# A change to a kernel

A Trainium2 kernel in raw Bass. Each change is traced through the code before it is run; then its result is given, and at the end why.

## The inputs

From the reference program:

~~~python
D_MODEL = 1024
BATCH = 1
SEQ = 2048
DEPTH = 1
GRID_W = 64
CTX_LEN = 256
RET_HEAD_DIM = 128
RET_WIDTH = D_MODEL // 2
RET_HEADS = RET_WIDTH // RET_HEAD_DIM
RET_CHUNK = 128
RET_EPS = 1e-5
ROPE_BASE = 10000.0
RWKV_HEAD_DIM = 64
RWKV_WIDTH = D_MODEL // 2
RWKV_HEADS = RWKV_WIDTH // RWKV_HEAD_DIM
DECAY_LORA = 64
ICLR_LORA = 64
GATE_LORA = 128
RWKV_EPS = 64e-5
N_EXPERTS = 16
EXPERT_FF = 1024
CAPACITY_FACTOR = 2
N_MOD = 6
NORM_EPS = 1e-6
STATE_SIZES = (RET_WIDTH, RET_WIDTH, RWKV_WIDTH, RWKV_WIDTH, DECAY_LORA, ICLR_LORA)
QUERY_SIZES = (RET_WIDTH, RET_WIDTH, RWKV_WIDTH, GATE_LORA, 2 * D_MODEL)
STATE_COLS = sum(STATE_SIZES)
IN_COLS = STATE_COLS + sum(QUERY_SIZES)
SHIFT_STATE_COLS = 2 * RWKV_WIDTH + DECAY_LORA + ICLR_LORA
SHIFT_QUERY_COLS = RWKV_WIDTH + GATE_LORA
SHIFT_COLS = SHIFT_STATE_COLS + SHIFT_QUERY_COLS
kernel_name = 'hybrid_retention_rwkv7_ecmoe_dit_layer'
_drawn_inputs = setup_inputs
def setup_inputs(seed: int = 0) -> dict:
    key = jax.random.key(seed)
    ks = iter(jax.random.split(key, 32))
    f32 = jnp.float32
    def nrm(shape, scale):
        return scale * jax.random.normal(next(ks), shape, f32)
    L, D = DEPTH, D_MODEL
    ret_init = jnp.log(-jnp.log1p(-(2.0 ** (-5.0 - jnp.arange(RET_HEADS, dtype=f32)))))
    return {
        'x': nrm((BATCH, SEQ, D), 1.0),
        'c': nrm((BATCH, D), 1.0),
        'ctx': nrm((BATCH, CTX_LEN, D), 1.0),
        'c_ctx': nrm((D,), 1.0),
        'w_mod': nrm((L, D, N_MOD * D), 0.5 * D ** -0.5),
        'b_mod': nrm((L, N_MOD * D), 0.02),
        'norm_g': 1.0 + nrm((L, 4, D), 0.05),
        'w_in': nrm((L, D, IN_COLS), D ** -0.5),
        'ret_log_decay': ret_init[None, None, :] + nrm((L, 2, RET_HEADS), 0.1),
        'ret_gn_g': 1.0 + nrm((L, RET_WIDTH), 0.05),
        'rwkv_mu': jax.random.uniform(next(ks), (L, 2, SHIFT_COLS), f32, 0.0, 0.5),
        'rwkv_k_k': 0.85 + nrm((L, RWKV_WIDTH), 0.05),
        'rwkv_k_a': 1.0 + nrm((L, RWKV_WIDTH), 0.05),
        'rwkv_r_k': nrm((L, RWKV_WIDTH), 0.1),
        'rwkv_w0': jax.random.uniform(next(ks), (L, 2, RWKV_WIDTH), f32, -6.0, 0.0),
        'rwkv_w2': nrm((L, 2, DECAY_LORA, RWKV_WIDTH), 0.5 * DECAY_LORA ** -0.5),
        'rwkv_a0': nrm((L, 2, RWKV_WIDTH), 0.1),
        'rwkv_a2': nrm((L, 2, ICLR_LORA, RWKV_WIDTH), ICLR_LORA ** -0.5),
        'rwkv_g2': nrm((L, GATE_LORA, RWKV_WIDTH), GATE_LORA ** -0.5),
        'rwkv_ln_g': 1.0 + nrm((L, RWKV_WIDTH), 0.05),
        'rwkv_ln_b': nrm((L, RWKV_WIDTH), 0.02),
        'w_br_ret': nrm((L, RET_WIDTH, D), RET_WIDTH ** -0.5),
        'w_br_rwkv': nrm((L, RWKV_WIDTH, D), RWKV_WIDTH ** -0.5),
        'w_out': nrm((L, D, D), D ** -0.5),
        'w_router': nrm((L, D, N_EXPERTS), D ** -0.5),
        'w_gate': nrm((L, N_EXPERTS, D, EXPERT_FF), D ** -0.5),
        'w_up': nrm((L, N_EXPERTS, D, EXPERT_FF), D ** -0.5),
        'w_down': nrm((L, N_EXPERTS, EXPERT_FF, D), EXPERT_FF ** -0.5),
    }
def setup_inputs(seed=0):
    import zlib
    import numpy as np
    out = dict(_drawn_inputs(seed))
    spreads = {}
    factors = {'rwkv_ln_b': 7.867, 'rwkv_a0': 3.592, 'rwkv_w2': 2.667}
    for name, (base, spread) in spreads.items():
        noise = np.random.default_rng([zlib.crc32(name.encode()), seed]).standard_normal(out[name].shape)
        drawn = base * np.exp(spread * noise) if base else spread * noise
        out[name] = jnp.asarray(drawn.astype(out[name].dtype))
    for name, factor in factors.items():
        out[name] = (out[name] * factor).astype(out[name].dtype)
    return out
~~~

## The kernel

This version passes the check below. Parts that the changes do not touch are left out, as marked.

~~~python
from contextlib import ExitStack
import numpy as np
import concourse.bass as bass
from concourse import mybir
F32 = mybir.dt.float32
F32R = mybir.dt.float32r
BF16 = mybir.dt.bfloat16
I32 = mybir.dt.int32
U32 = mybir.dt.uint32
ALU = mybir.AluOpType
ACT = mybir.ActivationFunctionType
AX = mybir.AxisListType
P = 128
# ... lines 14 to 17 left out
NT = TOK // P
CT = CTX // P
RH, RD = 4, 128
WH, WD = 8, 64
HALF = 512
# ... lines 23 to 29 left out
Z_RK, Z_RV, Z_K, Z_V, Z_WA, Z_GD, Z_RQ, Z_R, Z_RG, Z_MG = 0, 4, 8, 12, 16, 17, 18, 22, 26, 30
# ... lines 31 to 97 left out
def rwkv_chunks(nc, T, hold):
    C, HC, NG, GH, LEV, B = P, 64, 2, 4, 5, 4
    SLABS = 2 * NT
    LAST = SLABS - 1
    with Room(nc, "rwc") as room:
# ... lines 103 to 120 left out
        AR = [sb(f"AR{u}", [P, 4, 2, C]) for u in range(B)]
# ... lines 122 to 128 left out
        H = [sb(f"H{d}", [P, 4, WD]) for d in range(2)]
        Hb = [sb(f"Hb{d}", [P, 4, 2, WD]) for d in range(2)]
        fl = sb("fl", [P, 2, 4])
        F = [sb(f"F{u}", [P, 2, 4, WD]) for u in range(B)]
# ... lines 133 to 136 left out
        PB = [room.ps(f"PB{t}", [P, 512]) for t in range(2)]
        MB, RB = (XB, TP), (EB, PB[0])
# ... lines 139 to 141 left out
        side = lambda s: slice(HC * s, HC * s + HC)
        turn_of = lambda j, t: t if j % 2 == 0 else 1 - t
        exists = lambda j: 0 <= j < SLABS
        const_in, scan_in, low_ok, zero_ok, copy_ok = [sem(n) for n in ("const_in", "scan_in", "low_ok", "zero_ok", "copy_ok")]
        lds, lws, low_in = [[sem(f"{n}{d}") for d in range(2)] for n in ("lds", "lws", "low_in")]
        N = dict(um=1, am=1, m1=2, trm=3, bonm=1, t0m=2, xm=2 * LEV, tm=2 * LEV, ttm=LEV, em=2, gm=6, rhm0=1, rhm1=1, uum0=1, uum1=1, ym0=1, ym1=1, sm0=1, sm1=1,
                 m1d=4, xb0=2, tt0=2, xd=2 * LEV, ed=2, erc=2, gd=6, hadd0=1, hadd1=1, hup0=1, hup1=1,
                 scan=1, kd1=1, dd=1, kd2=1, dd2=1, bd=1, fld=1, dld=1, betad=1, kappad=1,
                 atb=2, tbc=2 * LEV, ttc=LEV - 1, t32=2, tt32=1, sgu=1, asg=1, eal=1, erho=1, ebk=1, fex=1, trc=3, bonc=1,
                 rhc0=1, rhc1=1, uc0=1, uc1=1, yc0=1, yc1=1, al=1, rho=1, bonp=1, imt=2, tth=1)
        S = {n: sem(n) for n in N}
# ... lines 153 to 156 left out
        def at(name, j, k=None):
            return N[name] * j + (N[name] if k is None else k) + START
# ... lines 159 to 162 left out
        def _(sp):
# ... lines 164 to 183 left out
            def store_rows(j, t):
                s = turn_of(j, t)
                sp.wait_ge(S[f"yc{t}"], at(f"yc{t}", j))
                sp.dma_start(T["y"][j % 2, ds(slab_at(j) + HC * s, HC), :], yo[t][side(1 - s), :]).then_inc(y_out[t], 16)
# ... lines 188 to 191 left out
            for s in range(2):
                sp.dma_start(first[side(s), :, :], T["first"][0:HC, :, 0:HC]).then_inc(const_in, 16)
                sp.dma_start(quad[side(s), :, :, :], T["quad"][0:HC, :, :, 0:HC]).then_inc(const_in, 16)
                sp.dma_start(level[side(s), :, :, :], T["level"][0:HC, :, 0:LEV, 0:HC]).then_inc(const_in, 16)
# ... lines 196 to 198 left out
            for h in range(SLABS + 3):
                if h + 2 < SLABS:
                    for n in ("am", "kd1", "kd2", "bd", "al", "rho", "bonp", "trm"):
                        sp.wait_ge(S[n], at(n, h))
                    load(h + 2)
                if h < SLABS:
# ... lines 205 to 209 left out
                if h == SLABS - 6:
# ... lines 211 to 216 left out
                    with nc.allow_non_contiguous_dma("decays of a head pair over the halves of the partitions, channel parameters over partitions"):
# ... lines 218 to 223 left out
            for t in range(2):
                sp.wait_ge(y_out[t], 16 * SLABS + START)
            sp.wait_ge(b_out, 16 * SLABS + START)
        @block.gpsimd
        def _(gp):
# ... lines 229 to 236 left out
            for d in range(2):
                gp.memset(Hb[d][:, :, :, :], 0.0)
# ... lines 239 to 241 left out
            def bonus(j):
                gp.wait_ge(lds[j % 2], 16 * NLD * (j // 2 + 1) + START)
                gp.wait_ge(S["kd2"], at("kd2", j))
# ... lines 245 to 247 left out
            def alpha(j):
# ... lines 249 to 251 left out
                gp.tensor_tensor(AR[j % B][:, :, 0, :], ld[j % 2]["kkn"][:, :, :], e_al[:, :, :], ALU.mult).then_inc(S["al"], 1)
            def rho(j):
                gp.wait_ge(S["erho"], at("erho", j))
                gp.tensor_tensor(AR[j % B][:, :, 1, :], ld[j % 2]["rS"][:, :, :], e_rho[:, :, :], ALU.mult).then_inc(S["rho"], 1)
# ... lines 256 to 270 left out
            for h in range(SLABS):
# ... lines 272 to 279 left out
        def _(act):
            cp = lambda out, in_, n: act.activation(out, in_, ACT.Copy).then_inc(S[n], 1)
            def decays(j):
                act.wait_ge(S["um"], at("um", j))
                if j:
                    act.wait_ge(S["dd2"], at("dd2", j - 1))
                act.activation(sg[:, :, :], f4(PB[1]), ACT.Sigmoid).then_inc(S["sgu"], 1)
            def learning(j):
# ... lines 288 to 290 left out
                act.activation(av[:, :, :], f4(PB[1]), ACT.Sigmoid).then_inc(S["asg"], 1)
# ... lines 292 to 309 left out
            def carry(j):
                act.wait_ge(S["fld"], at("fld", j))
                if j >= B:
                    act.wait_ge(S["hup0"], at("hup0", j - B))
                act.activation(F[j % B][:, :, :, :], fl[:, :, :, None].to_broadcast([P, 2, 4, WD]), ACT.Exp, scale=-DEC).then_inc(S["fex"], 1)
# ... lines 315 to 319 left out
            def turned(j, k):
                act.wait_ge(S["trm"], at("trm", j, k + 1))
                if j >= B:
                    act.wait_ge(S["sm1"], at("sm1", j - B))
                dst, src = ((v_t, TTP), (beta_t, XB[0]), (kappa_t, XB[1]))[k]
                cp(dst[j % B][:, :], src[:, :], "trc")
# ... lines 326 to 336 left out
                    cp(Tb[:, g, :, :], h4(TP[g]), "tbc")
                if l:
                    act.wait_ge(S["ttm"], at("ttm", j, l))
                    cp(TTb[:, :, :, :].rearrange("p g h c -> p (g h c)"), TTP[:, :], "ttc")
            def right_side(j, t):
                z = side(turn_of(j, t))
                act.wait_ge(S[f"rhm{t}"], at(f"rhm{t}", j))
                cp(R[t][z, :], PB[t][z, :], f"rhc{t}")
            def solved(j, t):
                z = side(turn_of(j, t))
                act.wait_ge(S[f"uum{t}"], at(f"uum{t}", j))
                cp(U[t][z, :], PB[t][z, :], f"uc{t}")
            def outputs(j, t):
                z = side(1 - turn_of(j, t))
                act.wait_ge(S[f"ym{t}"], at(f"ym{t}", j))
                if j:
                    act.wait_ge(y_out[t], 16 * j + START)
                cp(yo[t][z, :], PB[t][z, :], f"yc{t}")
            def inverses(j):
                for g in range(NG):
                    act.wait_ge(S["tm"], at("tm", j, 2 * LEV - 1 + g))
                    if j:
                        act.wait_ge(S["em"], at("em", j - 1, g + 1))
                        act.wait_ge(S["imt"], at("imt", j - 1, g + 1))
                    cp(T32[:, g, :, :], h4(TP[g]), "t32")
                act.wait_ge(S["ttm"], at("ttm", j))
                if j:
                    act.wait_ge(S["gd"], at("gd", j - 1))
                    act.wait_ge(S["tth"], at("tth", j - 1))
                cp(TT32[:, :, :, :].rearrange("p g h c -> p (g h c)"), TTP[:, :], "tt32")
            decays(0)
            learning(0)
            scale_bk(0)
            scale_al(0)
            scale_rho(0)
            carry(0)
            act.wait_ge(const_in, 16 * NCONST + START)
            act.activation(ident2b[:, :], ident2[:, :], ACT.Copy).then_inc(copy_ok, 1)
            act.activation(firstb[:, :, :], first[:, :, :], ACT.Copy).then_inc(copy_ok, 1)
            for g in range(NG):
                coupling(0, g)
            for k in range(3):
                turned(0, k)
            decays(1)
            learning(1)
            bonus(0)
            copies(0, 0)
            for h in range(SLABS + 2):
                n, inverting, prepare = h + 1, h < SLABS, h + 1 < SLABS
                if exists(h - 2):
                    right_side(h - 2, 1)
                if inverting:
                    copies(1, h)
                if exists(h - 2):
                    solved(h - 2, 1)
                if prepare:
                    scale_bk(n)
                if inverting:
                    copies(2, h)
                if prepare:
                    scale_al(n)
                if exists(h - 1):
                    right_side(h - 1, 0)
                if inverting:
                    copies(3, h)
                if prepare:
                    scale_rho(n)
                if exists(h - 2):
                    outputs(h - 2, 1)
                if exists(h - 1):
                    solved(h - 1, 0)
                if inverting:
                    copies(4, h)
                if prepare:
                    carry(n)
                if inverting:
                    inverses(h)
                if prepare:
                    coupling(n, 0)
                if exists(h - 1):
                    outputs(h - 1, 0)
                if h + 2 < SLABS:
                    decays(h + 2)
                if prepare:
                    coupling(n, 1)
                    for k in range(3):
                        turned(n, k)
                if prepare:
                    copies(0, n)
                if h + 2 < SLABS:
                    learning(h + 2)
                if prepare:
                    bonus(n)
        @block.vector
        def _(ve):
            tt = ve.tensor_tensor
            def running(j):
                ve.wait_ge(S["sgu"], at("sgu", j))
                if j:
                    ve.wait_ge(S["dld"], at("dld", j - 1))
                ve.tensor_tensor_scan(L[:, :, :].rearrange("p q t -> p (q t)"), scanm[:, :, :].rearrange("p q t -> p (q t)"),
                                      sg[:, :, :].rearrange("p q t -> p (q t)"), 0.0, ALU.mult, ALU.add).then_inc(S["scan"], 1)
            def key1(j):
                ve.wait_ge(lds[j % 2], 16 * NLD * (j // 2 + 1) + START)
                ve.wait_ge(S["asg"], at("asg", j))
                if j:
                    ve.wait_ge(S["bonp"], at("bonp", j - 1))
                ve.scalar_tensor_tensor(kd[:, :, :], av[:, :, :], -1.0, ld[j % 2]["kka"][:, :, :], ALU.add, ALU.mult).then_inc(S["kd1"], 1)
            def centred(j):
                ve.wait_ge(S["scan"], at("scan", j))
                if j:
                    for n in ("ebk", "eal", "erho"):
                        ve.wait_ge(S[n], at(n, j - 1))
                tt(halves(D), halves(L), halves(L)[:, :, :, 31:32].to_broadcast([P, 4, 2, HC]), ALU.subtract).then_inc(S["dd"], 1)
            def key2(j):
                ve.wait_ge(S["kd1"], at("kd1", j))
                tt(kd[:, :, :], kd[:, :, :], ld[j % 2]["kS"][:, :, :], ALU.add).then_inc(S["kd2"], 1)
            def exclusive(j):
                ve.wait_ge(S["dd"], at("dd", j))
                tt(D2[:, :, :], D[:, :, :], sg[:, :, :], ALU.subtract).then_inc(S["dd2"], 1)
            def removal(j):
                ve.scalar_tensor_tensor(bb[:, :, :], av[:, :, :], -1.0, ld[j % 2]["kkn"][:, :, :], ALU.mult, ALU.mult).then_inc(S["bd"], 1)
            def carried(j):
                d = j % 2
                upto, after = halves(L)[:, :, :, 31], halves(D)[:, :, :, HC - 1]
                enter, leave = (upto, after) if d == 0 else (after, upto)
                s, o = turn_of(j, 0), turn_of(j, 1)
                if j:
                    ve.wait_ge(S["fex"], at("fex", j - 1))
                if j >= 2:
                    ve.wait_ge(S["dld"], at("dld", j - 2))
                tt(fl[:, 0, :], enter[:, :, s], dl[d][:, :], ALU.add)
                tt(fl[:, 1, :], enter[:, :, o], leave[:, :, s], ALU.add).then_inc(S["fld"], 1)
                ve.wait_ge(S["fld"], at("fld", j))
                ve.tensor_copy(dl[d][:, :], leave[:, :, o]).then_inc(S["dld"], 1)
            def scaled(j):
                ve.wait_ge(S["ebk"], at("ebk", j))
                ve.wait_ge(S["bd"], at("bd", j))
                if j:
                    ve.wait_ge(S["trm"], at("trm", j - 1))
                tt(beta[:, :, :], bb[:, :, :], e_bk[:, :, :], ALU.mult).then_inc(S["betad"], 1)
                tt(kappa[:, :, :], kd[:, :, :], e_bk[:, :, :], ALU.mult).then_inc(S["kappad"], 1)
            def masked(j, z):
                ve.wait_ge(S["m1"], at("m1", j, z + 1))
                if j >= B:
                    ve.wait_ge(S["ym1"], at("ym1", j - B))
                for o in range(2):
                    tt(BK[j % B][:, GH * z + o:GH * z + o + 3:2, :, :].rearrange("p q k c -> p q (k c)"),
                       MB[z][o][:, :].rearrange("p (q m) -> p q m", q=2),
                       quad[:, j % 2, :, :].rearrange("p k c -> p (k c)")[:, None, :].to_broadcast([P, 2, 4 * HC]), ALU.mult).then_inc(S["m1d"], 1)
            def seeds(j, g):
                ve.wait_ge(S["atb"], at("atb", j, g + 1))
                if j:
                    ve.wait_ge(S["ttm"], at("ttm", j - 1))
                tt(Xb[:, g, :, :], ATb[:, g, :, :], firstb[:, j % 2, None, :].to_broadcast([P, GH, HC]), ALU.mult).then_inc(S["xb0"], 1)
                ve.wait_ge(S["xb0"], at("xb0", j, g + 1))
                tt(TTb[:, g, :, :], Xb[:, g, :, :], ident2b[:, None, :].to_broadcast([P, GH, HC]), ALU.add).then_inc(S["tt0"], 1)
            def levels(l, j):
                for g in range(NG):
                    ve.wait_ge(S["xm"], at("xm", j, 2 * l + g + 1))
                    tt(Xb[:, g, :, :], h4(XB[g]), level[:, j % 2, l, None, :].to_broadcast([P, GH, HC]), ALU.mult).then_inc(S["xd"], 1)
            def errors(j, g):
                ve.wait_ge(S["em"], at("em", j, g + 1))
                ve.wait_ge(S["imt"], at("imt", j, g + 1))
                tt(Er[:, g, :, :], h4(RB[g]), ImT[:, g, :, :], ALU.add).then_inc(S["ed"], 1)
            def rounded_error(j, g):
                ve.wait_ge(S["ed"], at("ed", j, g + 1))
                ve.tensor_copy(ErH[:, g, :, :], Er[:, g, :, :]).then_inc(S["erc"], 1)
            def refine(r, j, g):
                ve.wait_ge(S["gm"], at("gm", j, 2 * r + g + 1))
                tt(Gr[j % 2][:, g, :, :], h4(RB[g]), TT32[:, g, :, :], ALU.add).then_inc(S["gd"], 1)
            def state(j, t):
                d = j % 2
                u, k = (j, 1) if t == 0 else (j + 2, 0)
                ve.wait_ge(S[f"sm{t}"], at(f"sm{t}", j))
                hb = Hb[d][:, :, :, :]
                for o in range(2):
                    r = side(o)
                    ins = tt(H[d][r, :, :], EB[r, 0:256].rearrange("p (q c) -> p q c", q=4), hb[r, :, o, :], ALU.add)
                ins.then_inc(S[f"hadd{t}"], 1)
                ve.wait_ge(S["fex"], at("fex", u))
                ve.wait_ge(S[f"hadd{t}"], at(f"hadd{t}", j))
                for o in range(2):
                    r = side(o)
                    ins = tt(Hb[d][r, :, o, :], H[d][r, :, :], F[u % B][r, k, :, :], ALU.mult)
                ins.then_inc(S[f"hup{t}"], 1)
            ve.wait_ge(scan_in, 16 + START)
            running(0)
            for part in (key1, centred, key2, exclusive, removal):
                part(0)
            ve.wait_ge(zero_ok, 1 + START)
            carried(0)
            scaled(0)
            ve.wait_ge(const_in, 16 * NCONST + START)
            ve.wait_ge(copy_ok, 2 + START)
            for z in range(2):
                masked(0, z)
            for g in range(NG):
                seeds(0, g)
            running(1)
            for h in range(SLABS + 2):
                n, inverting, prepare = h + 1, h < SLABS, h + 1 < SLABS
                if inverting:
                    levels(0, h)
                if exists(h - 1):
                    refine(1, h - 1, 0)
                    refine(1, h - 1, 1)
                if prepare:
                    centred(n)
                if inverting:
                    levels(1, h)
                if prepare:
                    exclusive(n)
                if exists(h - 1):
                    refine(2, h - 1, 0)
                    refine(2, h - 1, 1)
                if prepare:
                    key1(n)
                if inverting:
                    levels(2, h)
                if prepare:
                    key2(n)
                if exists(h - 2) and exists(h):
                    state(h - 2, 1)
                if inverting:
                    levels(3, h)
                if prepare:
                    removal(n)
                    scaled(n)
                    carried(n)
                if inverting:
                    levels(4, h)
                if prepare:
                    masked(n, 0)
                if exists(h - 1):
                    state(h - 1, 0)
                if prepare:
                    masked(n, 1)
                    for g in range(NG):
                        seeds(n, g)
                if inverting:
                    for g in range(NG):
                        errors(h, g)
                        rounded_error(h, g)
                    refine(0, h, 0)
                    refine(0, h, 1)
                if h + 2 < SLABS:
                    running(h + 2)
        @block.tensor
        def _(pe):
            mm = pe.matmul
            def decays(j):
                d = j % 2
                pe.wait_ge(lws[d], 32 * (j // 2 + 1) + START)
                if j:
                    pe.wait_ge(S["asg"], at("asg", j - 1))
                if j >= 4:
                    pe.wait_ge(S["yc1"], at("yc1", j - 4))
                for q in range(4):
                    m = mm(f4(PB[1])[:, q, :], w2[:, d, q * P:q * P + P], wS[d][:, :], start=True, stop=True)
                m.then_inc(S["um"], 1)
            def learning(j):
                d = j % 2
                pe.wait_ge(S["sgu"], at("sgu", j))
                for q in range(4):
                    m = mm(f4(PB[1])[:, q, :], a2[:, d, q * P:q * P + P], aS[d][:, :], start=True, stop=True)
                m.then_inc(S["am"], 1)
            def pairs(j, z):
                u = j % B
                if z == 0:
                    for n in ("betad", "kappad", "al", "rho"):
                        pe.wait_ge(S[n], at(n, j))
                    if j:
                        pe.wait_ge(S["xd"], at("xd", j - 1))
                elif j:
                    pe.wait_ge(S["t32"], at("t32", j - 1))
                for q in (2 * z, 2 * z + 1):
                    for k, src in enumerate((beta, kappa)):
                        for o in range(2):
                            for s in range(2):
                                r, c = side(o), (256 * (q % 2) + 128 * k)
                                m = mm(MB[z][o][side(s), c:c + 128].rearrange("p (a c) -> p a c", a=2), src[r, q, side(s)],
                                       AR[u][r, q, :, side(s)], start=True, stop=True)
                m.then_inc(S["m1"], 1)
            def turn(j, k):
                if k == 0:
                    pe.wait_ge(lds[j % 2], 16 * NLD * (j // 2 + 1) + START)
                    if j:
                        pe.wait_ge(S["tt32"], at("tt32", j - 1))
                else:
# ... lines 627 to 631 left out
            def bonus(j):
                pe.wait_ge(S["trc"], at("trc", j, 2))
                pe.wait_ge(S["bonp"], at("bonp", j))
                for q in range(4):
                    m = mm(XB[0][32 * q:32 * q + 32, 0:C], ones32[:, :], bon[:, q, :], start=True, stop=True, skip_group_check=True)
                m.then_inc(S["bonm"], 1)
            def inverse_seed(j):
                pe.wait_ge(S["m1d"], at("m1d", j))
                pe.wait_ge(S["trc"], at("trc", j, 1))
                for g in range(NG):
                    pe.wait_ge(S["tt0"], at("tt0", j, g + 1))
                    for h in range(GH):
                        for z in map(side, range(2)):
                            mm(h4(TP[g])[z, h, :], TTb[z, g, h, :], ident2b[z, :], start=(h == 0), stop=False, skip_group_check=True)
                    for z in map(side, range(2)):
                        m = mm(TTP[z, 256 * g:256 * g + 256], ident2b[z, :], TTb[z, g, :, :].rearrange("p h c -> p (h c)"),
                               start=(g == 0), stop=False, skip_group_check=True)
                    m.then_inc(S["t0m"], 1)
            def couple(l, j):
# ... lines 651 to 653 left out
                for g in range(NG):
                    pe.wait_ge(S["tbc"], at("tbc", j, 2 * l + g + 1))
                    for h in range(GH):
                        for z in map(side, range(2)):
                            m = mm(h4(XB[g])[z, h, :], ATb[z, g, h, :], Tb[z, g, h, :], start=True, stop=True)
                    m.then_inc(S["xm"], 1)
            def double(l, j):
                for g in range(NG):
                    pe.wait_ge(S["xd"], at("xd", j, 2 * l + g + 1))
                    if l and g == 0:
                        pe.wait_ge(S["ttc"], at("ttc", j, l))
                    for h in range(GH):
                        for z in map(side, range(2)):
                            m = mm(h4(TP[g])[z, h, :], TTb[z, g, h, :], Xb[z, g, h, :], start=False, stop=l == LEV - 1, skip_group_check=True)
                    m.then_inc(S["tm"], 1)
                    for h in range(GH):
                        c = 256 * g + HC * h
                        for z in map(side, range(2)):
                            m = mm(TTP[z, c:c + HC], Xb[z, g, h, :], TTb[z, g, h, :], start=False, stop=l == LEV - 1, skip_group_check=True)
                m.then_inc(S["ttm"], 1)
            def errors(j, g):
                pe.wait_ge(S["t32"], at("t32", j, g + 1))
                if g == 0 and j:
                    pe.wait_ge(S["hadd0"], at("hadd0", j - 1))
                if g == 1 and j:
                    pe.wait_ge(S["yc0"], at("yc0", j - 1))
                for h in range(GH):
                    for z in map(side, range(2)):
                        m = mm(h4(RB[g])[z, h, :], BK[j % B][z, GH * g + h, 0, :], T32[z, g, h, :], start=True, stop=True)
                m.then_inc(S["em"], 1)
            def refine(r, j, g):
                if r == 0:
                    pe.wait_ge(S["erc"], at("erc", j, g + 1))
                    pe.wait_ge(S["tth"], at("tth", j))
                else:
                    pe.wait_ge(S["gd"], at("gd", j, 2 * (r - 1) + g + 1))
                left, right = (Er, Gr[j % 2]) if r else (ErH, TTh)
                for h in range(GH):
                    for z in map(side, range(2)):
                        m = mm(h4(RB[g])[z, h, :], left[z, g, h, :], right[z, g, h, :], start=True, stop=True)
                m.then_inc(S["gm"], 1)
            def values(j, t):
                u, z, o = j % B, side(turn_of(j, t)), side(1 - turn_of(j, t))
                if t == 0:
                    pe.wait_ge(S["gd"], at("gd", j))
                else:
                    pe.wait_ge(S["asg"], at("asg", min(j + 3, LAST)))
                    if j:
                        pe.wait_ge(S["yc1"], at("yc1", j - 1))
                for n in range(WH):
                    c = slice(WD * n, WD * n + WD)
                    mm(PB[t][z, c], BK[u][z, n, 2, :], v_t[u][z, c], start=(n == 0), stop=False, skip_group_check=True)
                    mm(PB[t][o, c], BK[u][z, n, 3, :], v_t[u][z, c], start=(n == 0), stop=False, skip_group_check=True)
            def from_state(j, t):
                u, s = j % B, turn_of(j, t)
                z, o = side(s), side(1 - s)
                if t:
                    pe.wait_ge(S["hup0"], at("hup0", j))
                elif j >= 2:
                    pe.wait_ge(S["hup1"], at("hup1", j - 2))
                for q in range(4):
                    c = slice(P * q, P * q + P)
                    hb = Hb[j % 2][:, q, :, :].rearrange("p o c -> p (o c)")
                    m = mm(PB[t][z, c], AR[u][:, q, 0, z], hb, start=False, stop=True, skip_group_check=True)
                    m = mm(PB[t][o, c], AR[u][:, q, 1, z], hb, start=False, stop=False, skip_group_check=True)
                m.then_inc(S[f"rhm{t}"], 1)
            def solve(j, t):
                z = side(turn_of(j, t))
                pe.wait_ge(S[f"rhc{t}"], at(f"rhc{t}", j))
                pe.wait_ge(S["gd"], at("gd", j))
                for n in range(WH):
                    c = slice(WD * n, WD * n + WD)
                    m = mm(PB[t][z, c], Gr[j % 2][z, n // GH, n % GH, :], R[t][z, c], start=True, stop=True)
                m.then_inc(S[f"uum{t}"], 1)
            def state(j, t):
                u, z = j % B, side(turn_of(j, t))
                pe.wait_ge(S[f"uc{t}"], at(f"uc{t}", j))
                pe.wait_ge(S["gd"], at("gd", j + t))
                if t == 0 and exists(j - 1) and exists(j + 1):
                    pe.wait_ge(S["hadd1"], at("hadd1", j - 1))
                for key, val in ((kappa_t[u], v_t[u]), (beta_t[u], U[t])):
                    for n in range(WH):
                        c = slice(WD * n, WD * n + WD)
                        m = mm(EB[side(n % 2), WD * (n // 2):WD * (n // 2) + WD], key[z, c], val[z, c],
                               start=(val is not U[t] and n < 2), stop=val is U[t], skip_group_check=True)
                m.then_inc(S[f"sm{t}"], 1)
            def outputs(j, t):
                u, s = j % B, turn_of(j, t)
                z, o = side(s), side(1 - s)
                pe.wait_ge(S[f"uc{t}"], at(f"uc{t}", j))
                for n in range(WH):
                    c = slice(WD * n, WD * n + WD)
                    m = mm(PB[t][o, c], BK[u][z, n, 1, :], U[t][z, c], start=False, stop=True, skip_group_check=True)
                m.then_inc(S[f"ym{t}"], 1)
            pe.wait_ge(low_in[0], 64 + START)
            pe.wait_ge(low_ok, 1 + START)
            decays(0)
            learning(0)
            pe.wait_ge(const_in, 16 * NCONST + START)
            pe.wait_ge(zero_ok, 1 + START)
            pe.wait_ge(copy_ok, 2 + START)
            for z in range(2):
                pairs(0, z)
            for k in range(3):
                turn(0, k)
            pe.wait_ge(low_in[1], 64 + START)
            pe.wait_ge(low_ok, 2 + START)
            decays(1)
            learning(1)
            bonus(0)
            inverse_seed(0)
            for h in range(SLABS + 2):
                p, n, inverting, prepare = h - 1, h + 1, h < SLABS, h + 1 < SLABS
                if exists(h - 2):
                    values(h - 2, 1)
                    from_state(h - 2, 1)
                if inverting:
                    couple(0, h)
                if exists(p):
                    refine(1, p, 0)
                    refine(1, p, 1)
                if inverting:
                    double(0, h)
                if exists(h - 2):
                    solve(h - 2, 1)
# ... lines 779 to 805 left out
                if h + 2 < SLABS:
                    decays(h + 2)
                if inverting:
                    double(4, h)
                if prepare:
# ... lines 811 to 813 left out
                if prepare:
# ... lines 815 to 818 left out
                if prepare:
# ... lines 820 to 823 left out
                if prepare:
# ... lines 825 to 827 left out
                if h + 2 < SLABS:
# ... lines 829 to 831 left out
                if prepare:
                    bonus(n)
def rwkv_mix(nc, T, hold, carry):
# ... lines 835 to 840 left out
    with Room(nc, "mix") as room:
        sb, sem = room.sb, room.sem
        ident, ln, eps = hold["ident"], carry["ln"], sb("eps", [P, 1])
        spread = carry["spread"]
        y = [carry["y0"]] + [sb(f"y{u}", [P, 2, HALF]) for u in range(1, B)]
# ... lines 846 to 852 left out
        raw = [carry["yr"], sb("yw", [P, 4, W])]
# ... lines 854 to 859 left out
        y_in = [carry["y_in"]] + [sem(f"y_in{u}") for u in range(1, B)]
        rows_in = [sem(f"rows_in{u}") for u in range(B)]
        w_in, gate_in, raw_in = carry["w_in"], [sem(f"gate_in{u}") for u in range(NG)], carry["raw_in"]
# ... lines 863 to 875 left out
        tok = lambda t: slice(CTX + t * P, CTX + (t + 1) * P)
# ... lines 877 to 987 left out
        def _(ve):
# ... lines 989 to 1037 left out
            def low_part(t):
                c = slice(t * P, (t + 1) * P)
# ... lines 1040 to 1096 left out
        def _(act):
# ... lines 1098 to 1111 left out
            def weighted(t):
                u = t % 2
                act.wait_ge(y_turned, t + 1 + START)
                if t == 0:
                    act.wait_ge(carry["const_in"], 48)
# ... lines 1117 to 1129 left out
            def high_part(t):
                c = slice(t * P, (t + 1) * P)
# ... lines 1132 to 1174 left out
        def _(pe):
            def spread_bonus(t):
                if t == 0:
                    pe.wait_ge(carry["const_in"], 48)
# ... lines 1179 to 1191 left out
            def products(i):
# ... lines 1193 to 1197 left out
                c = slice(m * P, (m + 1) * P)
# ... lines 1199 to 1252 left out
def mixer_output(nc, T, top, hold):
    NL, NW = LAT // P, 6
    with Room(nc, "mxo") as room:
# ... lines 1256 to 1276 left out
        (const_in, wr_in, wr_zero, gg_ok, w_hi, w_lo, m_hi, m_lo, made, sums, rooted, rec, sums2, rooted2, rec2, yg_ok, x1_ok, xs_ok, xh_ok) = [
            sem(n) for n in ("const_in", "wr_in", "wr_zero", "gg_ok", "w_hi", "w_lo", "m_hi", "m_lo", "made", "sums", "rooted", "rec", "sums2",
                             "rooted2", "rec2", "yg_ok", "x1_ok", "xs_ok", "xh_ok")]
        (turned, h_ok, parted, ev_ok, logged, mx_ok, sub_ok, ex_ok, den_ok, rden_ok, af_ok, ar_ok, a_turned, a_ok) = [sem(n) for n in (
            "turned", "h_ok", "parted", "ev_ok", "logged", "mx_ok", "sub_ok", "ex_ok", "den_ok", "rden_ok", "af_ok", "ar_ok", "a_turned", "a_ok")]
        wsrc = T["w_out"][0].rearrange("(k p) d -> k p d", p=P)
        msrc = T["mixT"].rearrange("(k p) t -> p k t", p=P)
        rows = lambda n: slice(n * P, (n + 1) * P)
        block = room.block()
        @block.sync
        def _(sp):
            def load_m(n):
                sp.dma_start(m[n % 2], msrc[:, :, rows(n)]).then_inc(m_in[n % 2], 16)
            def load_x(n):
                sp.dma_start(x[n % 2][:, :], T["tokens"][CTX + n * P:CTX + (n + 1) * P, :]).then_inc(x_in[n % 2], 16)
            def put(n):
                sp.wait_ge(x1_ok, n + 1 + START)
                sp.dma_start(T["x1"][rows(n), :], x1[n % 2][:, :]).then_inc(x1_out[n % 2], 16)
            def put_modulated(n):
                sp.wait_ge(xh_ok, n + 1 + START)
                sp.dma_start(T["xh"][rows(n), 0:D], xh[n % 2][:, :]).then_inc(xh_out[n % 2], 16)
# ... lines 1298 to 1331 left out
            with nc.allow_non_contiguous_dma("affinities behind the rows of the tokens"):
# ... lines 1333 to 1337 left out
        def _(act):
# ... lines 1339 to 1350 left out
            def moved(n):
                act.wait_ge(turned, n + 1 + START)
# ... lines 1353 to 1391 left out
        def _(ve):
# ... lines 1393 to 1405 left out
            for n in range(NL):
# ... lines 1407 to 1423 left out
                if n >= 2:
                    ve.wait_ge(xh_out[u], 16 * (n // 2) + START)
                    ve.wait_ge(turned, n - 1 + START)
# ... lines 1427 to 1442 left out
        def _(pe):
            def products(n, half):
# ... lines 1445 to 1449 left out
                c = slice(half * 512, half * 512 + 512)
# ... lines 1451 to 1453 left out
            def first_products():
                pe.wait_ge(m_lo, 1 + START)
                for k in range(KT):
                    pe.wait_ge(w_lo, k + 1 + START)
                    for half in range(2):
                        c = slice(half * 512, half * 512 + 512)
                        mm = product(pe, acc[0][:, c], (mh[0][:, k, :], ml[0][:, k, :]), (wh[:, k, c], wl[:, k, c]), k == 0, k == KT - 1)
                mm.then_inc(made, 1)
            def turn(n):
# ... lines 1463 to 1467 left out
                t.then_inc(turned, 1)
            def partial(n):
# ... lines 1470 to 1472 left out
                for k in range(KT):
                    q = k % 4
                    t = pe.matmul(part[32 * q:32 * q + 32, 0:P], wr[:, k, :], hT[:, k, :], start=(k < 4), stop=(k >= 4), skip_group_check=True)
# ... lines 1476 to 1503 left out
def choose(nc, T, top, first):
# ... lines 1505 to 1508 left out
    A, bits, ident, same, before, blocks, lanes, rep, slots = [top[n] for n in (
        "A", "bits", "ident", "same", "before", "blocks", "lanes", "rep", "slots")]
    raw, wh, wl, xg, offs, zero = [first[n] for n in ("raw", "wh", "wl", "xg", "offs", "zero")]
    with Room(nc, "cho") as room:
# ... lines 1513 to 1531 left out
        (cand_ok, cnt_ok, tot_ok, kept_ok, t_ok, step, summed, turned, hot_ok, found, placed, owned, zero_ok) = [sem(n) for n in (
            "cand_ok", "cnt_ok", "tot_ok", "kept_ok", "t_ok", "step", "summed", "turned", "hot_ok", "found", "placed", "owned", "zero_ok")]
# ... lines 1534 to 1560 left out
        def _(ve):
# ... lines 1562 to 1617 left out
            ve.wait_ge(turned, 1 + START)
# ... lines 1619 to 1648 left out
        def _(pe):
# ... lines 1650 to 1664 left out
            m.then_inc(turned, 1)
            pe.wait_ge(hot_ok, LO + HI + START)
            for g in range(4):
                for h in range(2):
                    for s in range(8):
                        m = pe.matmul(res[:, g, :, :, :].rearrange("p q f l -> p q (f l)"), hot[:, 4 * h:4 * h + 4, :, 8 * g + s].rearrange("p q k -> p (q k)"),
                                      told[:, :, :, 4 * h:4 * h + 4, 8 * g + s].rearrange("p f l q -> p q (f l)"), start=(h == 0 and s == 0), stop=(h == 1 and s == 7),
                                      skip_group_check=True)
# ... lines 1673 to 1677 left out
def experts(nc, T, top, first):
# ... lines 1679 to 1682 left out
    with Room(nc, "exp", start=START) as room:
# ... lines 1684 to 1690 left out
        rows = [[first["tab"][:, 2 * u + t, :] for t in range(2)] for u in range(2)]
# ... lines 1692 to 1695 left out
        (made, made0, turned, x_hi, x_lo, silu_ok, hid_ok, h_turned, h_hi, h_lo, rows_ok, row0_ok,
         spent, spent_v) = [sem(n) for n in ("made", "made0", "turned",
# ... lines 1698 to 1735 left out
        def _(gp):
# ... lines 1737 to 1743 left out
            def body(u, i, n):
                gp.wait_ge(turned, n * 2 + 2 + START)
# ... lines 1746 to 1749 left out
                def scatter(half, t, landed):
                    gp.indirect_dma_start(moe[half], bass.IndirectOffsetOnAxis(offs[u][t][:, 0:1], 0), rows[u][t][:, half * W:(half + 1) * W], None,
# ... lines 1752 to 1773 left out
        def _(pe):
            def turn(t, n):
# ... lines 1776 to 1779 left out
                m.then_inc(turned, 1)
# ... lines 1781 to 1787 left out
            def token_rows(out, s, t, k0, k1, x_high, x_low):
                c = slice(t * P, (t + 1) * P)
# ... lines 1790 to 1796 left out
            m.then_inc(turned, 1)
# ... lines 1798 to 1827 left out
        def _(act):
            def move(t, n, src=tp):
                act.wait_ge(turned, n * 2 + (t + 1) + START)
# ... lines 1831 to 1872 left out
        def _(ve):
# ... lines 1874 to 1882 left out
            def low(t, n, src=tp):
                ve.wait_ge(x_hi, n * 2 + (t + 1) + START)
                c = slice(t * P, (t + 1) * P)
# ... lines 1886 to 1939 left out
        eps_ok, gg_ok, sums, rooted, rec, mn_ok, o_ok = [sem(n) for n in (
            "eps_ok", "gg_ok", "sums", "rooted", "rec", "mn_ok", "o_ok")]
# ... lines 1942 to 1947 left out
        both = lambda t: t[:, :, :].rearrange("p s d -> p (s d)")
# ... lines 1949 to 1991 left out
def contract(pe, out, cond, wt):
    for k in range(KT):
        q = k % 4
        m = pe.matmul(out[32 * q:32 * q + 32, 0:256], cond[:, k, :], wt[:, k, :], start=(k < 4), stop=(k >= 4), skip_group_check=True)
    return m
def project(nc, T, ident, pick, rowmod, scale, biasT, cond, weights, tokens, channels, modulation):
# ... lines 1998 to 2001 left out
    S = len(ORDER)
# ... lines 2003 to 2006 left out
        for s, (b, row, kind, p, fn) in enumerate(ORDER):
# ... lines 2008 to 2032 left out
    with Room(nc, "fro", start=0) as room:
# ... lines 2034 to 2064 left out
        (const_ok, keep_ok, sums, root, recips, scaled, turned, hv_a, hv_v, hi_done, lo_done, mod_made, mod_moved, mod_added,
         late_ok, late_t, late_r, late_out, zeroed, zero_out) = [sem(n) for n in (
            "const_ok", "keep_ok", "sums", "root", "recips", "scaled", "turned", "hv_a", "hv_v", "hi_done", "lo_done", "mod_made", "mod_moved",
# ... lines 2068 to 2076 left out
        def _(sp):
            def rows_in(n):
                sp.wait_ge(turned, n - 2)
# ... lines 2080 to 2154 left out
                        gp.dma_start(tiled[kind + "S"][p, :, at:at + end - j0], y).then_inc(y_out[i % 4], 16)
# ... lines 2156 to 2187 left out
        def _(act):
# ... lines 2189 to 2199 left out
            def apply(n):
                r = int(n < CT)
                act.wait_ge(turned, n + 1)
# ... lines 2203 to 2309 left out
        def _(pe):
            def turn(n):
# ... lines 2312 to 2317 left out
                t.then_inc(turned, 1)
# ... lines 2319 to 2389 left out
        def _(ve):
# ... lines 2391 to 2396 left out
            def apply(n):
                r = int(n < CT)
                ve.wait_ge(turned, n + 1)
# ... lines 2400 to 2503 left out
def retention(nc, T, hold, carry):
    C, NB = P, 8
# ... lines 2506 to 2508 left out
    with Room(nc, "ret") as room:
# ... lines 2510 to 2523 left out
        kt, Rf, qf, qb, Sm, os, on = [[sb(f"{n}{u}", [P, 4 * C]) for u in range(2)] for n in ("kt", "Rf", "qf", "qb", "Sm", "os", "on")]
# ... lines 2525 to 2542 left out
        tile = lambda n: slice(n * C, (n + 1) * C)
        pair = lambda b: slice(CTX + b * 2 * C, CTX + (b + 1) * 2 * C)
        lat = lambda b: slice(b * 2 * C, (b + 1) * 2 * C)
        rows = lambda z, n, c: T["zT"][z * P:(z + n) * P, c].rearrange("(q p) t -> p q t", p=P)
# ... lines 2547 to 2549 left out
        def _(sp):
            def load_v(i, c):
                sp.dma_start(vb[i % 2], rows(Z_RV, 4, c)).then_inc(v_in[i % 2], 16)
            def load_x(i, z, b):
                sp.dma_start(xb[i % 2][:, :, :], rows(z, 4, pair(b))).then_inc(x_in[i % 2], 16)
            sp.dma_start(kR[:, :, 0:CTX], rows(Z_RK, 4, slice(0, CTX))).then_inc(kc_in, 16)
# ... lines 2556 to 2574 left out
            def load_g(b):
# ... lines 2576 to 2580 left out
                sp.dma_start(vb[i % 2], rows(Z_RG, 4, pair(b))).then_inc(v_in[i % 2], 16)
# ... lines 2582 to 2584 left out
            for n in range(LAT // C):
# ... lines 2586 to 2591 left out
                if n == 11:
                    for u in range(2):
                        sp.wait_ge(y_out[u], 32 + START)
                    sp.dma_start(carry["yr"][:, :, :], T["yrT"].rearrange("(k p) t -> p k t", p=P)[:, :, 0:4 * C]).then_inc(carry["raw_in"], 16)
                    sp.dma_start(carry["y0"][:, :, :], T["y"][:, CTX:CTX + P, :].rearrange("d p c -> p d c")).then_inc(carry["y_in"], 16)
                    sp.dma_start(carry["spread"][:, :, :], T["spread"]).then_inc(carry["const_in"], 16)
                    with nc.allow_non_contiguous_dma("channel parameters over partitions"):
                        for j, name in enumerate(("rwkv_ln_g", "rwkv_ln_b")):
                            sp.dma_start(carry["ln"][:, j, :], T[name].rearrange("a (t p) -> p (a t)", p=P)).then_inc(carry["const_in"], 16)
                    sp.wait_ge(q_rot, NB + START)
                    for u in range(4):
                        sp.dma_start(hold["tab"][:, u, :], T["w_br_ret"][0][u * P:(u + 1) * P, :]).then_inc(carry["w_in"][u], 16)
# ... lines 2604 to 2701 left out
        def _(ve):
# ... lines 2703 to 2762 left out
            def forward(n):
# ... lines 2764 to 2768 left out
                for q in range(2):
                    c = slice(q * 256, (q + 1) * 256)
# ... lines 2771 to 2829 left out
        def _(pe):
# ... lines 2831 to 2851 left out
            def outer(out, key, n):
                for e in range(4):
                    for j in range(2):
                        h = 2 * (e // 2) + j
                        m = mm(out[64 * j:64 * j + 64, e * P:(e + 1) * P], key[:, e * P + 64 * j:e * P + 64 * j + 64], vt[:, n, h * RD:(h + 1) * RD],
                               start=True, stop=True, skip_group_check=True)
# ... lines 2858 to 2883 left out
            def scores(n):
# ... lines 2885 to 2890 left out
                for q in range(2):
                    for a in range(2):
                        for j in range(2):
                            r = slice(64 * j, 64 * j + 64)
                            m = mm(s_p[:, j, q * C:(q + 1) * C], kR[r, 2 * q + a, tile(n)], qR[b % 2][r, 2 * q + a, h * C:(h + 1) * C],
                                   start=(a == 0), stop=(a == 1), skip_group_check=True)
                m.then_inc(s_made, 1)
            def outputs(n):
# ... lines 2899 to 2908 left out
                for j in range(2):
                    for q in range(2):
                        mm(out(q, j), Sm[u][:, (2 * j + q) * C:(2 * j + q + 1) * C], vt[:, n, (2 * q + j) * RD:(2 * q + j + 1) * RD],
                           start=(q == 0), stop=False, skip_group_check=True)
                for q in range(2):
                    for a in range(2):
                        for x, st in ((qf[u], Rf[u][:, q * 256:(q + 1) * 256]), (qb[u], Rb[:, n, q, :])):
                            for j in range(2):
                                r = slice(64 * j, 64 * j + 64)
                                m = mm(out(q, j), x[r, (2 * q + a) * C:(2 * q + a + 1) * C], st[r, a * RD:(a + 1) * RD], start=False,
                                       stop=(a == 1 and x is qb[u]), skip_group_check=True)
# ... lines 2920 to 2946 left out
def tile_order():
# ... lines 2948 to 2950 left out
    turned = ctx[0:4] + [ctx[5], ctx[4], (Z_GD, "gd", 0, ACT.Copy)] + ctx[6:9] + [(Z_R + p, "r", p, ACT.Copy) for p in range(4)]
# ... lines 2952 to 2954 left out
    for i in range(46):
        if i % 3 == 1 and nt < 14:
            rest.append(turned[nt])
# ... lines 2958 to 3033 left out
def build(nc, arrays):
# ... lines 3035 to 3040 left out
    with Room(nc, "hold", start=0) as room:
# ... lines 3042 to 3046 left out
        with Room(nc, "carry", start=0) as part:
            carry = {"yr": part.sb("yr", [P, 4, 512]), "y0": part.sb("y0", [P, 2, HALF]), "y_in": part.sem("y_in"), "raw_in": part.sem("raw_in"),
                     "w_in": [part.sem(f"w_in{u}") for u in range(4)], "spread": part.sb("spread", [2 * WH, 4, P]), "ln": part.sb("ln", [P, 2, 4]),
                     "const_in": part.sem("const_in")}
            retention(nc, T, hold, carry)
            rwkv_mix(nc, T, hold, carry)
# ... lines 3053 to 3064 left out
~~~

## The check

Each version is built for the chip and then run in the instruction-level simulator with its race detector on. The run must end, and the outputs must be finite and agree with the reference within bounds. A version can fail by a data race, a semaphore race, a deadlock, NaN or inf, wrong values, a read of memory that it has not written, or a refusal by the build. The simulator fills memory that was never written with NaN and refuses most reads of bytes that still belong to an earlier tile. The race detector takes semaphore waits and drains, with what follows from them, as order. Queue order serves between TensorE's matmuls and transposes, except in the row-tile case below; on another engine it does not order a compute instruction's write after an earlier compute instruction's read, whatever the distance. It also counts as data races, when nothing orders them, two engines on one PSUM bank and 32-partition quadrant, reads included; two matmuls from different row tiles of one tiling mode into one bank and quadrant; and two Pool instructions in which different Q7 cores both read or both write the same 16 partitions, the cores being counted from each operand's start partition. A wait on an engine's compute instruction covers its earlier compute instructions. Most reads of SBUF or PSUM bytes last written under another tensor's name are refused, padding included.

## Change 1, to the kernel above

~~~diff
--- before.py
+++ after.py
@@ -711,11 +711,12 @@
                     pe.wait_ge(S["hup0"], at("hup0", j))
                 elif j >= 2:
                     pe.wait_ge(S["hup1"], at("hup1", j - 2))
-                for q in range(4):
-                    c = slice(P * q, P * q + P)
-                    hb = Hb[j % 2][:, q, :, :].rearrange("p o c -> p (o c)")
-                    m = mm(PB[t][z, c], AR[u][:, q, 0, z], hb, start=False, stop=True, skip_group_check=True)
-                    m = mm(PB[t][o, c], AR[u][:, q, 1, z], hb, start=False, stop=False, skip_group_check=True)
+                for e in range(2):
+                    for q in range(4):
+                        for k, rows, head in ((0, z, e), (1, o, 1 - e)):
+                            c = P * q + WD * head
+                            m = mm(PB[t][rows, c:c + WD], AR[u][side(head), q, k, z], Hb[j % 2][side(head), q, head, :], start=False, stop=k == 0,
+                                   skip_group_check=True)
                 m.then_inc(S[f"rhm{t}"], 1)
             def solve(j, t):
                 z = side(turn_of(j, t))
~~~

### Trace

1. The diff has one hunk, in the tensor block's `from_state(j, t)`.
   - Four pairs of 128-row matmuls, each with a `[P, 128]` moving operand `hb`, become 2 × 4 × 2 = 16 matmuls.
   - Each new one contracts the 64 rows `side(head)` of `AR[u]` and `Hb[j % 2]`, with 64 columns.
   - Outputs stay in `PB[t]`, rows `z` or `o`. `m.then_inc(S[f"rhm{t}"], 1)` stays on the last matmul.
   - No semaphore, pool or tile changes.

2. Is the arithmetic the same?
   - The vector block writes `Hb[d][r, :, o, :]` with `r = side(o)` only, and Pool clears the rest with `gp.memset(Hb[d][:, :, :, :], 0.0)`. So head 0 lives in rows 0–63 and head 1 in rows 64–127, and the off-blocks are zero.
   - The old product over 128 rows therefore gave column `P*q + 64*head` only from rows `side(head)`. The new one reads exactly that block.
   - Coverage: e=0 gives (z, head 0) and (o, head 1); e=1 gives (z, head 1) and (o, head 0). All eight 64-column groups are covered in both row halves, once each.
   - `k` picks `AR[..., 0, z]` for `z` and `AR[..., 1, z]` for `o`, as before. Values agree.

3. Are the operands legal?
   - The stationary operand is `[64, 64]` and the moving one `[64, 64]`; both start at partition 0 or 64.
   - Outputs start at partition 0 or 64, with 64 fp32 columns inside one 2 KiB bank. The shapes match, and `rows`, `head` and `c` are local names.

4. Do the accumulate bits survive?
   - `values` runs first, with `start=(n == 0)` on rows `z` and on rows `o`, and writes all 512 columns of each.
   - The new matmuls have `start=False`, so they add onto set bits. No clear falls between.

5. Which row tile writes which quadrants? A contraction over 64 rows makes the row tile depend on `head`: rows 0–63 or rows 64–127. Take j=0, t=0, with `turn_of(0, 0)` = 0, so z = 0–63 and o = 64–127, and the bank is `PB[0]`.
   - e=0, q=0..3: row tile 0 into partitions 0–63 and row tile 64 into partitions 64–127. These pairs use different quadrants.
   - e=1, q=0: row tile 64 into partitions 0–63, then row tile 0 into partitions 64–127.
   
   So between (e=0, q=3, k=0) and (e=1, q=0, k=0) the same bank and quadrants 0 and 1 receive writes from two row tiles of one 64×64 mode. The second product likewise crosses in quadrants 2 and 3.

6. Does anything order that crossing?
   - The body has no wait between e=0 and e=1, and only the final matmul increments. The waits `hup0`/`hup1` come before the loop.
   - Queue order is the only candidate. The Trainium skill's PSUM page says that different row tiles cannot access one PSUM bank at the same time and that software must synchronise them; two TensorE writes from different row tiles of one tiling mode into one bank and quadrant raise the collision error. The check's rule also excepts row tiles from queue order. Disjoint columns (`WD * head`) do not help, since the unit is bank and quadrant.
   - The question therefore stays open as an unordered conflict.

7. Did the older text avoid this on its own?
   - `pairs` gives each row half its own bank through `MB[z][o]`, and `inverse_seed`, `couple` and `errors` pair row half `z` with output half `z`.
   - The old `from_state` contracted all 128 rows, so no two row tiles of one mode met within it.
   - The change creates the meeting.

8. A second meeting lies at the entry. `values(0, 0)` contracts rows `z` = 0–63 into both halves of `PB[0]`, the last being `mm(PB[t][o, c], BK[u][z, n, 3, :], ...)`. Then e=0, k=1 writes half `o` from row tile 64. For j ≥ 2 only `hup1` stands between, which comes from the vector engine's update for chunk j − 2, not from these matmuls. This too is unordered.

9. The remaining places:
   - Reads of `Hb` still follow `hup0` or `hup1`, and for the first chunks follow `zero_ok`, whose incrementing lines are left out.
   - Reads of `AR` follow `al` and `rho`, waited for in `pairs`.
   - `right_side` still waits on `rhm`, posted by the last matmul.
   - No wait was added and no increment was moved or removed, so no cycle is added.

10. Weighing: the values, bits, operands and waits hold. The row-tile conflict sits in straight-line code executed on every call of `from_state`, first at `values(0, 0)` into `from_state(0, 0)` and again at the switch from e=0 to e=1. It is present on every schedule, before any output could be compared. The forecast is a data race on a `PB` bank between matmuls of different row tiles.

Verdict before the run: it fails with a data race (chance of passing: 5 in 100).

### Result

The version failed with a data race.

~~~text
PsumBankConflict: PSUM bank conflict (core 0): PE WRITE(rwc__PB0) and the earlier PE WRITE(rwc__PB0) both use PSUM bank 6, partitions 64-95, and nothing orders them: the earlier instruction is PE instruction #5846 and engine PE is only synchronized with PE instructions through #5806. PSUM collision: two Tensor Engine matmuls from different row tiles (stationary operands at SBUF partitions 0 and 64, tiling mode 64x64) write the same PSUM bank quadrant (partitions 64-127 and 64-127) without ordering. The PE array runs different row tiles of one tiling mode concurrently; on trn2 this is NRT error 1004 (PSUM_COLLISION) at 4 or more fp32 columns per matmul and silently wrong sums at 1-2 columns.
Prior Instruction I-19354 :  PE Matmult out=[dt.float32@rwc__PB0_set+33216:[[512, 64], [1, 64]]] in=[dt.float32@rwc__v_t0_set+448:[[512, 64], [1, 64]], dt.float32@rwc__BK0_set+1984:[[2048, 64], [1, 64]]] start_tensor_calc=False stop_tensor_calc=False tile_size=(64, 64) tile_position=(0, 64) 
Current Instruction I-19356 :  PE Matmult out=[dt.float32@rwc__PB0_set+32832:[[512, 64], [1, 64]]] in=[dt.float32@rwc__Hb0_set+32832:[[512, 64], [1, 64]], dt.float32@rwc__AR0_set+65664:[[1024, 64], [1, 64]]] start_tensor_calc=False stop_tensor_calc=False tile_size=(64, 64) tile_position=(64, 64) 
~~~

## Trying a fix

Step 8 found it. I-19354 is the last `values(0, 0)` product, row tile 0; I-19356, row tile 64, is `e=0`, `q=0`, `k=1` (offset 32832 is partition 64, column 64). Both write `PB[0]` partitions 64-127. Step 5's later crossing needs ordering too.

~~~diff
--- before.py
+++ after.py
@@ -145,5 +145,5 @@
         const_in, scan_in, low_ok, zero_ok, copy_ok = [sem(n) for n in ("const_in", "scan_in", "low_ok", "zero_ok", "copy_ok")]
         lds, lws, low_in = [[sem(f"{n}{d}") for d in range(2)] for n in ("lds", "lws", "low_in")]
-        N = dict(um=1, am=1, m1=2, trm=3, bonm=1, t0m=2, xm=2 * LEV, tm=2 * LEV, ttm=LEV, em=2, gm=6, rhm0=1, rhm1=1, uum0=1, uum1=1, ym0=1, ym1=1, sm0=1, sm1=1,
+        N = dict(um=1, am=1, m1=2, trm=3, bonm=1, t0m=2, xm=2 * LEV, tm=2 * LEV, ttm=LEV, em=2, gm=6, rhm0=2, rhm1=2, uum0=1, uum1=1, ym0=1, ym1=1, sm0=1, sm1=1,
                  m1d=4, xb0=2, tt0=2, xd=2 * LEV, ed=2, erc=2, gd=6, hadd0=1, hadd1=1, hup0=1, hup1=1,
                  scan=1, kd1=1, dd=1, kd2=1, dd2=1, bd=1, fld=1, dld=1, betad=1, kappad=1,
@@ -712,11 +712,13 @@
                 elif j >= 2:
                     pe.wait_ge(S["hup1"], at("hup1", j - 2))
-                for e in range(2):
+                for head in (s, 1 - s):
+                    if head != s:
+                        pe.wait_ge(S[f"rhm{t}"], at(f"rhm{t}", j, 1))
                     for q in range(4):
-                        for k, rows, head in ((0, z, e), (1, o, 1 - e)):
+                        for k, rows in ((0, z), (1, o)):
                             c = P * q + WD * head
                             m = mm(PB[t][rows, c:c + WD], AR[u][side(head), q, k, z], Hb[j % 2][side(head), q, head, :], start=False, stop=k == 0,
                                    skip_group_check=True)
-                m.then_inc(S[f"rhm{t}"], 1)
+                    m.then_inc(S[f"rhm{t}"], 1)
             def solve(j, t):
                 z = side(turn_of(j, t))
~~~

Head `s` contracts the row tile that `values` used, so queue order serves. The other head waits for the first head's last matmul, which covers `values` as well. `solve` still follows `rhc`, now after two `rhm` counts per chunk, and `right_side` takes its total from `N`. The wait depends only on an earlier PE increment, so it adds no cycle. The main risk is a left-out line that assumes one `rhm` count, which is unlikely. Chance of passing: 91 in 100.

The patched version passed the check.

The run confirms that the patched version passes; it was not run on a chip. The patch cures the fault: the 64-row products stay, and both crossings are ordered, the entry by row tile and the head switch by the `rhm` wait. No run tested the two parts apart. It gives up overlap: each pass uses one row tile instead of two, and the second pass waits for the first. The printed lines show no other place to mend.

## Why change 1 failed

The Trainium skill's PSUM page and the message give the rule: row tiles of one tiling mode run concurrently, so queue order does not separate their writes to one bank and quadrant. Before the change, `from_state` contracted all 128 rows and stayed out of the 64x64 mode.

A chip is harmed: the page measured error 1004 at 4 or more columns, and these have 64.

The trace in hindsight. The forecast of a data race was right. Steps 5, 6 and 8 decide the case, and they hold: step 8 holds the reported pair and step 6 supplies the rule.

Step 10 ranked the entry before the e switch, and the reported instructions agree. The crossing of step 5, at the e switch, is real by the same rule but was not reached. The patched version leaves neither unordered. The message confirms, on the entry pair, the rule that step 6 applied to the e switch. Step 9 leaned on left-out lines for who increments `zero_ok`.

To carry over. When a matmul is split from 128 contracted rows into smaller row tiles, list the row tile and output quadrant of every TensorE write to that bank, the matmuls before and after the loop included, and look for a completion wait wherever the row tile changes, within one tiling mode, on a quadrant.
